# A change to a kernel

A Trainium2 kernel in Tile. Each change is traced through the code before it is run; then its result is given, and at the end why.

## The inputs

From the reference program:

~~~python
D_MODEL = 2048
BATCH = 1
SEQ = 256
DEPTH = 1
PLE_DIM = 256
R_HEADS = 16
R_HEAD = 64
R_WIDTH = R_HEADS * R_HEAD
DECAY_LORA = 64
AAA_LORA = 64
GATE_LORA = 160
R_GN_EPS = 64e-5
RWKV_COLS = 3 * R_WIDTH + DECAY_LORA + AAA_LORA + GATE_LORA
M_HEADS = 8
M_QK = 64
M_V = 128
M_WIDTH = M_HEADS * M_V
CONV_K = 4
CHUNK = 128
M_NORM_EPS = 1e-6
MLSTM_COLS = 2 * M_HEADS * M_QK + 2 * M_WIDTH + 2 * M_HEADS
GATE_COLS = 2 * D_MODEL
IN_COLS = RWKV_COLS + MLSTM_COLS + GATE_COLS
N_GROUPS = 4
EXPERTS_PER_GROUP = 8
N_EXPERTS = N_GROUPS * EXPERTS_PER_GROUP
TOP_K = 2
D_EXPERT = 512
MOE_BLOCK = 128
LN_EPS = 1e-5
ALPHA = (2 * DEPTH) ** 0.25
BETA = (8 * DEPTH) ** -0.25
kernel_name = 'hybrid_rwkv7_mlstm_hmoe_block'
F32 = jnp.float32
~~~

The reference program's inputs, by name, type and shape:

~~~text
x: float32 [1, 256, 2048]
p: float32 [1, 1, 256, 256]
w_in: float32 [1, 2048, 10544]
mu_shift: float32 [1, 3360]
w0: float32 [1, 1024]
w_w2: float32 [1, 64, 1024]
a0: float32 [1, 1024]
w_a2: float32 [1, 64, 1024]
w_g2: float32 [1, 160, 1024]
k_k: float32 [1, 1024]
k_a: float32 [1, 1024]
r_k: float32 [1, 16, 64]
lnx_w: float32 [1, 1024]
lnx_b: float32 [1, 1024]
conv_w: float32 [1, 4, 1024]
conv_b: float32 [1, 1024]
i_bias: float32 [1, 8]
f_bias: float32 [1, 8]
mh_w: float32 [1, 1024]
b_gate: float32 [1, 4096]
w_br: float32 [1, 1024, 2048]
w_bm: float32 [1, 1024, 2048]
w_out: float32 [1, 2048, 2048]
ln1_w: float32 [1, 2048]
ln1_b: float32 [1, 2048]
w_rg: float32 [1, 2048, 4]
b_rg: float32 [1, 4]
w_re: float32 [1, 2048, 32]
b_re: float32 [1, 32]
w_gate: float32 [1, 32, 2048, 512]
w_up: float32 [1, 32, 2048, 512]
w_down: float32 [1, 32, 512, 2048]
w_pg: float32 [1, 2048, 2048]
w_ple: float32 [1, 256, 2048]
ln2_w: float32 [1, 2048]
ln2_b: float32 [1, 2048]
~~~

## The kernel

This version passes the check below. Parts that the changes do not touch are left out, as marked.

~~~python
import math
from collections import deque
from contextlib import ExitStack, nullcontext
import numpy as np
import concourse.bass as bass
import concourse.tile as tile
from concourse import mybir
from concourse._compat import with_exitstack
FT = mybir.dt.float32
FR = mybir.dt.float32r
I32 = mybir.dt.int32
AF = mybir.ActivationFunctionType
# ... lines 13 to 16 left out
T = 256
NE = 32
# ... lines 19 to 28 left out
_CST = {}
_n = 0
for _name, _w in (("ident", 128), ("tris", 128), ("tri", 128), ("blk", 128), ("ones", 128),
                  ("io32", 32), ("eye32", 32), ("eye64", 64), ("nm1", 64), ("lv", 320), ("room", 64),
                  ("row4", 2), ("tile", 1), ("m64", 128)):
    _CST[_name] = _n
    _n += _w
NCST = _n
def _constants():
# ... lines 38 to 40 left out
    def put(name, a):
        c[:, _CST[name]:_CST[name] + a.shape[1]] = a
    put("ident", p == j)
    put("tri", p <= j)
    put("tris", p < j)
# ... lines 46 to 53 left out
    put("eye32", p % 32 == np.arange(32)[None, :])
# ... lines 55 to 57 left out
    return c
def _selectors():
    s = np.zeros((128, 8, 128), np.float32)
    for h in range(8):
        s[h::64, h, :] = 1.0
    return s.reshape(128, 1024)
PG_AT = (3, 4, 5, 7, 8, 11, 12, 14, 15, 16)
RANK = [0, 1, 22, 25, 15, 16, 10, 9, 12, 5, 17, 11, 7, 8, 20, 19, 13, 3, 18, 14, 2, 26, 23, 6, 28, 4, 27, 21, 29, 24,
        30, 31]
N_32, N_64, N_96 = 17, 9, 7
NPG = 206
AHEAD, FAR = 4, 10
SPARE = 12
SPARE_0 = 12
LN2_POOL = (0, 2, 4, 6)
LAST_N = 5
FILL = {0: 8, 4: 22, 8: 45, 9: 36, 11: 36, 12: 55, 16: 37, 17: 36, 19: 8, 23: 29}
SPARE_L = 5
HOOK_W = (-4, 2, 8, 14, 20, 26)
Y_LV = (2, 2, 1, 1, 1, 1, 1, 1, 1, 1)
Y_BA = 3
Y_END = (2, 2, 2, 1, 1, 1, 1, 1, 1, 1, 3, 1, 1, 1, 1, 1, 1)
Y_PRO = (1, 1, 1, 2, 1, 1, 2, 2, 1, 1, 1, 1, 1, 2, 1, 2)
ORDER = (("m", 0, 0, 1, 2), ("m", 1, 2), ("g", 0), ("m", 1, 0, 1), ("g", 1, 2, 3, 4), ("m", 2, 2, 0, 1), ("g", 5, 6),
         ("m", 3, 2), ("m", 3, 0, 1), ("g", 7, 8, 9, 10, 11, 12, 13, 14, 15))
def _carve(t, off, *dims, p0=0, p1=128):
    n = int(np.prod(dims))
    ap = t[p0:p1, off:off + n]
    if len(dims) > 1:
        names = "abcde"[:len(dims)]
        ap = ap.rearrange("p (%s) -> p %s" % (" ".join(names), " ".join(names)),
                          **{m: d for m, d in zip(names, dims)})
    return ap
@with_exitstack
def hybrid_block(ctx: ExitStack, tc: tile.TileContext, xt, xp, vec, cst, sel8, rows, ln1c, pt, w_lora, w_rkv, w_qk,
# ... lines 93 to 95 left out
    mm = pe.matmul
    sb = ctx.enter_context(tc.tile_pool(name="sb", bufs=1))
# ... lines 98 to 107 left out
    B = [big(i, FR if i in (2, 7, 8, 9, 11) else FT) for i in range(12)]
    M = sb.tile([128, 1024], FT, name="M")
    C = sb.tile([128, NCST - 128], FT, name="C")
# ... lines 111 to 116 left out
    def cst_(name, w=None, o=0):
        return C[:, _CST[name] + o:_CST[name] + o + (w or 128)]
    def v_(name, i):
        return V[:, _VEC[name] + i:_VEC[name] + i + 1]
    ident = cst_("ident")
# ... lines 122 to 136 left out
    lwt = _carve(M, 0, 512)
    lg1t = _carve(M, 512, 128)
    zl = _carve(M, 768, 256)
# ... lines 140 to 156 left out
    def issue(n, q_=sp):
        while state["dma"] < min(n, len(loads)):
            i = state["dma"]
            ncol, src = loads[i]
            dst = wraw[i % 4][:, :src.shape[1] * ncol].rearrange("p (k n) -> p k n", n=ncol)
            q_.dma_start(dst, src)
# ... lines 163 to 168 left out
        slots.append(tuple(_carve(t, o, 512) for t, o in at_))
        fits.append(ok)
        used.append(since)
    def split(n, now):
        while state["split"] < min(n, len(subs)):
# ... lines 174 to 184 left out
            src, (h, l) = wraw[d % 4][:, second * w:second * w + w], (a[:, :w] for a in slots[s_])
            act.activation(h, src, AF.Copy)
            dve.tensor_tensor(l, src, h.bitcast(FT), op=OP.subtract)
# ... lines 188 to 228 left out
    def run(hi):
        i = state["sub"]
        while i < len(subs) and subs[i][0] < hi:
# ... lines 232 to 242 left out
            first, last = k == 0, k + (2 if kind == "T" else 1) == nk
# ... lines 244 to 250 left out
            else:
                x = mv(k)
                mh, ml = x[:, 0], x[:, 1]
                def block(tb, mh=mh, ml=ml, h=h, l=l, first=first, last=last, o=pt_):
                    o, ts_ = o[:, tb, :], slice(tb * 128, tb * 128 + 128)
                    mm(o, mh[:, ts_], h, start=first, stop=False)
# ... lines 257 to 285 left out
    mid = _carve(K1, 3352, 8, 1)
# ... lines 287 to 300 left out
    sets = [{n: _carve(*h[n], *d) for n, d in dims.items()} for h in (homes_a, homes_b)]
# ... lines 302 to 306 left out
    def total(p_, dst=None):
        dst = tmp[0] if dst is None else dst
        n = dst.shape[1]
        act.activation(dst, p_[:, :n, 256:], AF.Copy)
        dve.tensor_tensor(dst, dst, p_[:, :n, :256], op=OP.add)
        return dst
    def total_slow(p_, dst=None):
        dst = tmp[0] if dst is None else dst
        n = dst.shape[1]
        act.activation(dst, p_[:, :n, 256:], AF.Copy)
        yield
        dve.tensor_tensor(dst, dst, p_[:, :n, :256], op=OP.add)
        yield
        return dst
    def shift_mix(dst, src, mu, omu):
        act.activation(dst, src, AF.Identity, bias=0.0, scale=omu)
        dve.scalar_tensor_tensor(dst[:, 1:], src[:, :255], mu, dst[:, 1:], op0=OP.mult, op1=OP.add)
    def shift_chunks(dst, src, mu, omu):
        s = src.rearrange("p (j n) -> p j n", n=64)
        act.activation(dst, s, AF.Identity, bias=0.0, scale=omu)
# ... lines 327 to 330 left out
    def evac_lora(u):
        def f(p_):
            if u == 0:
                t = total(p_)
# ... lines 335 to 338 left out
            total(p_, igfg[:, None, :])
# ... lines 340 to 346 left out
    def evac_mixed(g, w):
        name, lock, old = (("mu_r", "zr", g - 1), ("mu_k", "zr", g - 1), ("mu_v", "zv", g - 2))[w]
        dst = (zr, zk, zv[:, g % 2])[w]
        def f(p_):
            t = yield from total_slow(p_)
# ... lines 352 to 362 left out
    half = (slice(0, 64), slice(64, 128))
# ... lines 364 to 366 left out
    quarter = lambda p_, o=0: p_[:, o:o + 256].rearrange("p (j n) -> p j n", n=64)
    def opening(g):
        zvg = zv[:, g % 2]
        PR, bon, scal, BA, Tm, PT, vN, QK = (sets[g % 2][n] for n in ("PR", "bon", "scal", "BA", "Tm", "PT", "vN", "QK"))
        gg = [sets[g % 2]["gg%d" % c] for c in range(2)]
# ... lines 372 to 390 left out
        mm(pn, cst_("blk"), ss.rearrange("p c t -> p (c t)"), start=True, stop=True)
# ... lines 392 to 397 left out
        for c in range(2):
            act.activation(gg[c], pg[c][:, :256], AF.Copy)
# ... lines 400 to 402 left out
        dve.tensor_copy(mid, cs[:, :, 32:33])
        yield Y_PRO[3]
        act.activation(ss.rearrange("p c t -> p (c t)"), pn, AF.Sqrt)
        dve.tensor_tensor(cs, cs, mid.to_broadcast([128, 8, 65]), op=OP.subtract)
# ... lines 407 to 448 left out
        act.activation(vN.rearrange("p j n -> p (j n)"), pv, AF.Copy)
        for w, a in ((0, Q), (1, Kp)):
# ... lines 451 to 453 left out
            act.activation(QK[:, w].rearrange("p j n -> p (j n)"), pq[:, :384], AF.Copy)
        pb = bank()
        mm(pb, cst_("blk"), zr.rearrange("p c t -> p (c t)"), start=True, stop=True)
# ... lines 457 to 460 left out
        for tb in range(2):
            for i in range(2):
                j = 2 * tb + i
                for w, a in enumerate((Kp, Q)):
                    o = 256 * i + 128 * w
                    for c, q in quads:
                        mm(pBs[tb][q][half[c], o:o + 128].rearrange("p (w t) -> p w t", w=2), a[half[q], j, c, :],
                           PR[half[q], j, :, c, :], start=True, stop=True)
# ... lines 469 to 475 left out
        dve.tensor_tensor(G, BA[:, :, :, 2, :].rearrange("p q j n -> p j q n"),
                          cst_("nm1", 64)[:, None, None, :].to_broadcast([128, 4, 2, 64]), op=OP.mult)
        gf = G.rearrange("p j q n -> p (j q) n")
        dve.tensor_tensor(gf, gf, bc(cst_("eye64", 64), 8), op=OP.add)
# ... lines 480 to 483 left out
    def cross(s):
        for q in range(2):
            pool.tensor_copy(Gx[s][half[q]], Gd[s][half[1 - q], :, q])
    def closing(a, b):
        ends = [ending(g) for g in (a, b)]
        for k in range(11):
            X = bank(), bank()
            up, last = (sets[(k + i) % 2] for i in range(2))
            if k:
                for j in range(4):
                    for c, q in quads:
                        G = Gd[(k + 1) % 2][half[q], j, q, :] if c == q else Gx[(k + 1) % 2][half[q], j, :]
                        mm(X[q][half[c], 256 + 64 * j:320 + 64 * j], G, M1[half[q], c, j, :], start=True, stop=True)
            if k < 10:
                Tm, BA, Xs, vN = (up[n] for n in ("Tm", "BA", "Xs", "vN"))
                for j in range(4):
                    for c, q in quads:
                        mm(X[c][half[q], 64 * j:64 * j + 64], BA[half[c], q, j, 2, :], Tm[half[c], j, q, :], start=True,
                           stop=True)
                if k < 2:
                    px = bank()
                    for q in range(2):
                        for j in range(4):
                            for c in range(2):
                                o = 256 * q + 64 * j
                                mm(px[half[c], o:o + 64], BA[half[c], q, j, 0, :], vN[half[c], j, half[q]], start=True,
                                   stop=True)
                if k in (2, 3):
                    PR, PT, pp = up["PR"], up["PT"], bank()
# ... lines 513 to 515 left out
                    act.activation(PT.rearrange("p j n -> p (j n)"), pp[:, :384], AF.Copy)
                for c in range(2):
                    act.activation(M1[:, c], quarter(X[c]), AF.Copy, scale=-1.0)
                if k < 2:
                    act.activation(Xs.rearrange("p q j n -> p (q j n)"), px, AF.Copy)
            if k:
                Tm, lv = last["Tm"], bc(cst_("lv", 64, (k - 1) // 2 * 64).bitcast(I32), 4)
# ... lines 523 to 541 left out
    def ending(g):
        PR, bon, yN, ysq, Sj, IE, scal, mean, rstd, BA, Tm, UW, Xs, PT, vN, QK = (sets[g % 2][n] for n in (
            "PR", "bon", "yN", "ysq", "Sj", "IE", "scal", "mean", "rstd", "BA", "Tm", "UW", "Xs", "PT", "vN", "QK"))
        wait = iter(Y_END)
        P = (bank(), bank())
        for q in range(2):
            for j in range(4):
                for c in range(2):
                    mm(P[q][half[c], 64 * j:64 * j + 64], Tm[half[c], j, q, :], BA[half[c], q, j, 3, :], start=True,
                       stop=True)
            for j in range(3):
                for c in range(2):
                    o = 256 + 64 * j
                    mm(P[q][half[c], o:o + 64], Tm[half[c], j, q, :], QK[half[c], 0, j, half[q]], start=True,
                       stop=True)
        act.activation(UW[:, 0], P[0][:, :448], AF.Copy, scale=-1.0)
# ... lines 558 to 560 left out
        for j in range(3):
            for w in range(2):
                for c, q in quads:
                    o = 256 + 64 * j
                    lhs, rhs = ((QK[half[c], 1, j, half[q]], vN[half[c], j, half[q]]) if w == 0 else
                                (UW[half[c], q, o:o + 64], Xs[half[c], q, j, :]))
                    mm(P[c][half[q], 64 * j:64 * j + 64], lhs, rhs, start=w == 0, stop=w == 1)
        for j in (1, 2):
            for c, q in quads:
                o = 320 + 64 * j
                mm(P[c][half[q], o:o + 64], PT[half[c], j - 1, half[q]], UW[half[c], q, 256 + 64 * j:320 + 64 * j],
                   start=True, stop=True)
        for j in (1, 2, 3):
            for c, q in quads:
                o = 128 + 64 * j
                mm(P[c][half[q], o:o + 64], PT[half[c], j - 1, half[q]], UW[half[c], q, 64 * j:64 * j + 64],
# ... lines 577 to 580 left out
        for c in range(2):
            dve.tensor_tensor(IE[:, c], P[c][:, 384:].rearrange("p (j n) -> p j n", n=64),
                              bc(cst_("eye64", 64), 2), op=OP.add)
# ... lines 584 to 588 left out
        pick_I = lambda p_, j: [mm(p_[q][half[q], 256 + 64 * c:320 + 64 * c], IE[half[q], c, j - 1, :],
                                   Sj[half[q], c, j - 1, :], start=True, stop=True) for c in range(2) for q in range(2)]
        pick_I((P[0], P[0]), 1)
        for j in range(4):
            for w in range(2):
                for c, q in quads:
                    lhs, rhs = ((BA[half[c], q, j, 1, :], vN[half[c], j, half[q]]) if w == 0 else
                                (UW[half[c], q, 64 * j:64 * j + 64], Xs[half[c], q, j, :]))
                    mm(P[q][half[c ^ q], 64 * j:64 * j + 64], lhs, rhs, start=w == 0, stop=w == 1)
# ... lines 598 to 600 left out
        for q in range(2):
            act.activation(yN[:, :, q], quarter(P[q]), AF.Copy)
# ... lines 603 to 605 left out
        pick_y = lambda j: [mm(P[q][half[c ^ q], 64 * j - 64:64 * j], PR[half[q], j, 1, c, :], Sj[half[q], c, j - 1, :],
# ... lines 607 to 609 left out
        for c, q in quads:
            n = half[q]
# ... lines 612 to 634 left out
        py = bank()
# ... lines 636 to 639 left out
        for c, q in quads:
            act.activation(yT[half[q], c].rearrange("p (j n) -> p j n", j=4), pyc[half[q], c ^ q], AF.Identity,
                           scale=v_("lnx_w", 2 * g + c)[half[q]], bias=v_("lnx_b", 2 * g + c)[half[q]])
# ... lines 643 to 646 left out
        for c in range(2):
            dve.tensor_tensor(yT[:, c], yT[:, c], sets[g % 2]["gg%d" % c], op=OP.mult)
        yield next(wait)
        hi, lo_ = (yr[:, 2 * g:2 * g + 2, n] for n in range(2))
        act.activation(hi, yT, AF.Copy)
# ... lines 652 to 683 left out
    def evac_qk(u):
        w = u // 2
        dst = (qT, kT)[w]
        def f(p_):
            t = yield from total_slow(p_)
            while free["end"] < 3:
                yield
            for c in range(2):
                src, i = t[:, c], 2 * u + c
                d = dst[:, i % 4]
                act.activation(d, src, AF.Identity, scale=v_("cw3", i), bias=v_("conv_b", i))
                for j in range(1, 4):
                    if j == 2:
                        yield
                    dve.scalar_tensor_tensor(d[:, j:], src[:, :256 - j], v_("cw%d" % (3 - j), i), d[:, j:],
# ... lines 699 to 707 left out
    def evac_mv(w):
        def f(p_):
            while free["end"] < 3:
                yield
            for tb in range(2):
                act.activation(vm_[:, tb, 4 * w:4 * w + 4, :128], p_[:, tb].rearrange("p (h n) -> p h n", h=4),
                               AF.Copy)
# ... lines 715 to 720 left out
    def evac_o(u):
        def f(p_):
            while free["end"] < 3:
                yield
            t = yield from total_slow(p_, so[:, 2 * u:2 * u + 2])
# ... lines 726 to 730 left out
    def mlstm():
# ... lines 732 to 753 left out
        mm(pa[:, :8], cst_("tri"), lt1[:, 0], start=True, stop=True)
        mm(pa[:, 8:16], cst_("ones"), lt1[:, 0], start=True, stop=False)
        mm(pa[:, 8:16], cst_("tri"), lt1[:, 1], start=False, stop=True)
# ... lines 757 to 785 left out
        def masked(p):
            ed = ew[p % 2].rearrange("p i (a b) -> p i a b", b=128)[:, :, ::2, :]
            dve.tensor_tensor(ed, ed, cst_("tri")[:, None, None, :].to_broadcast([128, 2, 2, 128]), op=OP.mult)
# ... lines 789 to 812 left out
        def copy_out(p):
            for i, h in heads(p):
                for tb in range(2):
                    act.activation(hN[:, tb, h, :], pair(p, i)[:, tb, :128], AF.Copy, scale=den[:, i, tb:tb + 1])
# ... lines 817 to 862 left out
        for h2 in range(5):
# ... lines 864 to 882 left out
            act.activation(hi, yTm, AF.Copy)
            dve.tensor_tensor(lo_, yTm, hi.bitcast(FT), op=OP.subtract)
            yield 2
    def evac_gate(u):
        def f(p_):
            if u == 8:
                B[11] = big(11)
                gates.append(_carve(B[11], 0, 16, 256))
                homes.extend([(B[11], 2048, 2048), (C, _CST["eye64"], 512), (C, _CST["tri"], 256), (B[11], 512, 512)])
            t = yield from total_slow(p_, gates[u // 8][:, 2 * u % 16:2 * u % 16 + 2])
# ... lines 893 to 898 left out
    def evac_br(u):
        def f(p_):
            gt, t = gates[0][:, 2 * u:2 * u + 2], (yield from total_slow(p_))
            dve.scalar_tensor_tensor(gt, gt, 1.0, t, op0=OP.add, op1=OP.mult)
        return f
    def evac_bm(u):
        def f(p_):
            if u == 0:
                mix.extend(_carve(big(i, FR), 0, 8, 2, 256) for i in (4, 5))
                tmp[0] = M.rearrange("p (a t) -> p a t", t=256)[:, 0::3]
            t = yield from total_slow(p_)
# ... lines 910 to 915 left out
            act.activation(hi, gr, AF.Copy, scale=0.5)
# ... lines 917 to 930 left out
    def add_rows(u, tb, p_):
        x1, = xa
        o = slice(512 * u, 512 * u + 512)
        dve.scalar_tensor_tensor(x1[:, tb, o], x1[:, tb, o], ALPHA, p_[:, tb], op0=OP.mult, op1=OP.add)
    def so_far():
        cmb = _carve(rw, 612, 512)
        act.activation(cmb, held[0], AF.Copy)
        plg.append(bank2())
        for tb in range(2):
            for i, (o, n) in enumerate(((0, 32), (32, 4))):
                mm(plg[0][:, tb, o:o + n], cmb[:, 256 * i + 128 * tb:256 * i + 128 * tb + 128],
                   cst_("eye32", n, 32 - n), start=i == 0, stop=False)
    def close(p_, blocks):
        x1, = xa
        def turn_rows(tb):
# ... lines 946 to 948 left out
            act.activation(xrT()[:, 4:, tb * 128:tb * 128 + 128], pz.rearrange("p (k t) -> p k t", k=4), AF.Copy)
# ... lines 950 to 954 left out
        add_rows(3, 0, p_)
# ... lines 956 to 961 left out
        add_rows(3, 1, p_)
# ... lines 963 to 966 left out
    def evac_out(u):
        def f(p_):
# ... lines 969 to 971 left out
            for tb in range(2):
                add_rows(u, tb, p_)
# ... lines 974 to 977 left out
            for half in range(2):
                pz, k0 = held[1 + (2 * u + half) % 3], 4 * u + 2 * half
# ... lines 980 to 983 left out
                act.activation(fl(xrT()[:, k0 % 8:k0 % 8 + 2]), pz, AF.Copy)
# ... lines 985 to 991 left out
    def place(i):
        if wg_[i] is None:
            wg_[i] = big(i)
        return wg_[i]
    QS = (2, 1, 0, 3)
    seq = []
    for e in (*range(NE - 2), NE - 1):
        seq += [("gu", e, q) for q in QS]
        seq += [("pg", PG_AT.index(e), 0)] if e in PG_AT else []
        seq += [("dn", e, 0), ("dn", e, 1)]
    parts = ("gu", 0, 3)
# ... lines 1003 to 1016 left out
    idle, at = deque((9, 0, 1, 2, 3, 10, 4, 6, 5, 7)), {}
    sp_count = {}
    def load(key, n, x=None, q_=None):
        kind, e, q = key
        w, sp = place(n), q_ or nc.sync
        of = lambda a, i: a[e, i] if x is None else a[bass.ds(x, 1), i].rearrange("o p f -> (o p) f")
        if kind == "pg":
            sp.dma_start(w[:, :18 * NPG], w_pg[e])
        elif kind == "gu":
# ... lines 1026 to 1030 left out
    def fetch(n=99):
        n = min(n, len(idle), len(seq) - len(at))
        while n:
            keys, e = [], seq[len(at)][1]
            kind = seq[len(at)][0]
# ... lines 1036 to 1039 left out
            while n and len(at) < len(seq) and (seq[len(at)][0] == "pg") == (kind == "pg") and seq[len(at)][1] == e:
                key = seq[len(at)]
                at[key] = idle.popleft()
                keys.append(key)
                n -= 1
            with tc.If(sp_count[e][0] > 0) if cond else nullcontext():
                for key in keys:
                    load(key, at[key], sp_count[e][1] if cond else None)
    def refill(keys, last=False):
        if keys:
            was = dict(at), tuple(idle), dict(sp_count)
            release(*keys)
            fetch()
            if not last:
                for d, o in ((at, was[0]), (sp_count, was[2])):
# ... lines 1055 to 1060 left out
    def release(*keys):
        idle.extend(at[key] for key in keys)
# ... lines 1063 to 1095 left out
    at_step[next(i for i, (u, k, _) in enumerate(subs) if u == len(units) - 2 and k == 8)] = lambda: fetch(1)
    second = [u for u, (_, _, _, _, f) in enumerate(units) if f.__qualname__.split(".")[-3] == "evac_gate"][8]
    x_left = next(i for i, (u, k, _) in enumerate(subs) if u == n_in - 1 and k == 8)
# ... lines 1099 to 1101 left out
    ones_0, warm_0 = _carve(M, 768, 128), bank()
# ... lines 1103 to 1105 left out
    for i in range(FILL.get(0, 0)):
# ... lines 1107 to 1118 left out
    def part_x(k0, n=4):
        s, d = slice(k0, k0 + n), xm[k0 // 8][:, k0 % 8:k0 % 8 + n]
        act.activation(d[:, :, 0], xraw[:, s], AF.Copy)
        dve.tensor_tensor(d[:, :, 1], xraw[:, s], d[:, :, 0].bitcast(FT), op=OP.subtract)
    def small():
        act.dma_start(C, cst[:, :NCST - 128])
# ... lines 1125 to 1139 left out
    for s_ in sets:
# ... lines 1141 to 1147 left out
    ptT = _carve(M, 256, 2, 256)
# ... lines 1149 to 1158 left out
    def fold_sums():
        pz = bank()
        mm(pz[:, :36], cst_("ones"), wsum, start=True, stop=True)
        mm(pz[:, 64:100], cst_("ones"), bsum, start=True, stop=True)
        dve.tensor_copy(wsum, pz[:, :36])
        dve.tensor_tensor(brt, brt, pz[:, 64:100], op=OP.add)
        dve.tensor_tensor(bsum[:, :32], cst_("io32", 32), cst_("eye32", 32), op=OP.mult)
        dve.tensor_reduce(ec, bsum[:, :32], axis=AX.X, op=OP.add)
    below = _carve(V, 0, 8, 8)
    def put_below():
        io = cst_("io32", 8)
# ... lines 1170 to 1184 left out
    lgt = _carve(M, 0, 2, 36)
# ... lines 1186 to 1203 left out
    def turn_all():
        for k0 in range(0, 16, 2):
# ... lines 1206 to 1210 left out
            for j in range(2):
                src, w, b = pt_[:, j * 256:j * 256 + 256], lnc[:, 0, k0 + j:k0 + j + 1], lnc[:, 1, k0 + j:k0 + j + 1]
                if j:
                    dve.tensor_scalar(x1T[0][:, k0 + j], src, w, b, op0=OP.mult, op1=OP.add)
                else:
                    act.activation(x1T[0][:, k0 + j], src, AF.Identity, scale=w, bias=b)
        for k0 in range(0, 16, 4):
            for tb in range(2):
# ... lines 1219 to 1221 left out
                src = pt_.rearrange("t (k p) -> t k p", k=4)
                dst = acc[:, tb].rearrange("t (p k) -> t k p", k=16)[:, k0:k0 + 4, :]
                dve.scalar_tensor_tensor(dst, src, ALPHA, dst, op0=OP.mult, op1=OP.add)
    def ple(u):
        n = min(NPG, D - NPG * u)
        o = slice(NPG * u, NPG * u + n)
        w, wp = (_carve(place(at["pg", u, 0]), *a) for a in ((0, 16, NPG), (16 * NPG, 2, NPG)))
# ... lines 1229 to 1243 left out
        sg = _carve(flat(xgo[0]), 0, 2, NPG)[:, :, :n]
# ... lines 1245 to 1248 left out
    def rt(*dims):
        n = int(np.prod(dims))
        a = _carve(M, ro[0], *dims)
        ro[0] += n
        return a
    def better(src, n, count_):
        t = _carve(M, 136 - n, 2, n, n)
        dve.tensor_tensor(t, src[:, :, None, :].to_broadcast([128, 2, n, n]),
                          src[:, :, :, None].to_broadcast([128, 2, n, n]), op=OP.subtract)
# ... lines 1258 to 1262 left out
    lp, le = _carve(M, 72, 2, 4, 8), rt(2, 8)
# ... lines 1264 to 1278 left out
    for i in range(SPARE):
        mm(spare[:, :128], ident, cst_("ones"), start=True, stop=True)
    prk, pct = bank(), bank()
    fe = lambda a, tb: a[:, tb].rearrange("p g e -> p (g e)")
    mm(prk[:, :64], cst_("tris"), msel.rearrange("p s g e -> p (s g e)"), start=True, stop=False)
    mm(prk[:, 32:64], cst_("ones"), fe(msel, 0), start=False, stop=True)
    mm(pct[:, :32], cst_("ones"), fe(msel, 0), start=True, stop=False)
    mm(pct[:, :32], cst_("ones"), fe(msel, 1), start=False, stop=True)
# ... lines 1287 to 1290 left out
    hot0 = _carve(M, 0, 2, 128).rearrange("p s (e n) -> p s e n", e=4)
    def hot_first(e):
        dve.tensor_tensor(hot0[:, :, 2 + e], rnk.rearrange("p s g e -> p s (g e)")[:, :, e:e + 1].to_broadcast([128, 2, 32]),
                          cst_("io32", 32)[:, None, :].to_broadcast([128, 2, 32]), op=OP.is_equal)
# ... lines 1295 to 1325 left out
    turned, one = _carve(rq, 768, 512, p1=32), _carve(st, 160, 32)
# ... lines 1327 to 1329 left out
    def diagonal(dst, a):
        dve.tensor_tensor(kt, a, cst_("eye32", 32), op=OP.mult)
        dve.tensor_reduce(dst, kt, axis=AX.X, op=OP.add)
    def ranks():
        dve.scalar_tensor_tensor(key, counts, 64.0, cst_("io32", 32), op0=OP.mult, op1=OP.subtract)
# ... lines 1335 to 1337 left out
        dve.tensor_scalar(kt[:, :2], cst_("io32", 2), 0.0, 4.0e6, op0=OP.mult, op1=OP.add)
# ... lines 1339 to 1342 left out
        dve.tensor_scalar(key[:, :2], cst_("io32", 2), -1.0, 6.0e4, op0=OP.mult, op1=OP.add)
# ... lines 1344 to 1346 left out
        dve.tensor_scalar(perm, cst_("io32", 32), 1.0e4, rc, op0=OP.add, op1=OP.is_equal)
# ... lines 1348 to 1357 left out
    def sort_rows():
        pz = bank()
        for w, a in enumerate((rnk, wts)):
            for tb in range(2):
                pe.transpose(pz[:32, (2 * w + tb) * 128:(2 * w + tb) * 128 + 128], fe(a, tb), ident)
        act.activation(turned, pz[:32, :], AF.Copy)
    def sort():
        po = bank()
        for i in range(4):
            mm(po[:, 32 * i:32 * i + 32], turned[:, 128 * i:128 * i + 128], perm[:32], start=True, stop=True)
        for a, o in ((rnk, 0), (wts, 64)):
            dve.tensor_copy(a.rearrange("p s g e -> p (s g e)"), po[:, o:o + 64])
    xg = [_carve(B[11], 512 * n, 16, 32) for n in range(2)]
    yo_ = _carve(B[11], 1024, 512)
    SWT = _carve(B[11], 1792, 256)
    yq = _carve(B[11], 2048, 2048)
    OH = [_carve(M, 0, 2, 128), _carve(B[11], 1536, 2, 128)]
    hb = _carve(M, 768, 128)
    OHo = _carve(M, 896, 2, 32)
    OHn = _carve(M, 960, 2, 32)
    rsh = sm[:, 12:14]
    wsl, wsl2, wso = sm[:, 14:15], V1[:, 17:18], V1[:, 18:19]
    xgo = [_carve(C, _CST[n], 16, 32) for n in ("eye64", "tris")]
    hbo = [_carve(sm, 32, 128), _carve(V, 0, 128)]
    flat = lambda a: a.rearrange("p k s -> p (k s)")
    def hots(g):
        return OH[g % 2].rearrange("p s (e n) -> p s e n", e=4)
    def steps(g):
        return [(j, 4 * g - 2 + j) for j in range(4) if g or j > 1]
    def column(a, e):
        return a.rearrange("p s g e -> p s (g e)")[:, :, col(e)]
    def hot_quad(g):
# ... lines 1390 to 1397 stand in the diff
        for k in range(4):
            for j in range(4):
                o = (piece(4 * k + j, w).rearrange("p (a f) -> p a f", a=2) if ("gu", e, q) == parts else
# ... lines 1401 to 1406 stand in the diff
        dve.scalar_tensor_tensor(dst, dst, half, pu[:, 128:256], op0=OP.mult, op1=OP.mult)
    def turn_h(h, ph=None):
        ph = bank() if ph is None else ph
        pe.transpose(ph[:, :128], h, ident)
        act.activation(h, ph[:, :128], AF.Copy)
        return h
    def down(e, hT_, pd=None, cs=range(4), on=False):
        pd = bank() if pd is None else pd
        for c in cs:
            w = _carve(place(at["dn", e, c // 2]), 0, 2, 2048)
            for j in range(4):
                mm(pd[32 * j:32 * j + 32, :], hT_[:, 32 * c:32 * c + 32], w[:, c % 2, 512 * j:512 * j + 512],
                   start=c == 0 and not on, stop=c == 3)
        return pd
    def weigh_group(g):
        for j, e in steps(g):
            dve.tensor_tensor(hots(g)[:, :, j], hots(g)[:, :, j],
# ... lines 1424 to 1427 left out
        act.activation(SWT, pw[:, :256], AF.Copy)
    def scatter(p0=0, p1=128, fresh=False):
        for j in range(4):
            o = slice(512 * j, 512 * j + 512)
            for tb in range(2):
                pz = bank()
                mm(pz, SWT[p0:p1, tb * 128:tb * 128 + 128], yq[p0:p1, o], start=True, stop=True)
                if fresh:
                    dve.tensor_copy(acc[:, tb, o], pz)
                else:
                    dve.tensor_tensor(acc[:, tb, o], acc[:, tb, o], pz, op=OP.add)
    def hot(dst, e, base, n):
        dve.tensor_scalar(rsh, column(rnk, e), float(-base), None, op0=OP.add)
        for tb in range(2):
# ... lines 1442 to 1448 stand in the diff
        for tb in range(2):
# ... lines 1450 to 1455 stand in the diff
    def turned_to(dst, pz, i=slice(0, 4)):
        n = i.stop - i.start
        w, b = (lnc[:, m].rearrange("p (j i) -> p i j", i=4)[:, i, :, None].to_broadcast([128, n, 4, 32])
                for m in range(2))
        d = dst.rearrange("p (j i) s -> p i j s", i=4)[:, i]
        dve.tensor_tensor(d, pz.rearrange("p (i j s) -> p i j s", i=4, s=32)[:, i], w, op=OP.mult)
        dve.tensor_tensor(d, d, b, op=OP.add)
    def turn(yo, dst):
        pz = bank()
        for i in range(4):
            pe.transpose(pz[:, 128 * i:128 * i + 128], yo[:, 128 * i:128 * i + 128], ident)
        turned_to(dst, pz)
    def first_rows(dst):
        oh, rk = hots(0)[:, :, 2], ranks()
        o = lambda i, j=0: slice(512 * j + 128 * i, 512 * j + 128 * i + 128)
        def picked(i):
            pz = bank()
            for tb in range(2):
                for j in range(4):
                    mm(pz[32 * j:32 * j + 32, o(i)], oh[:, tb, :], x1[:, tb, o(i, j)], start=tb == 0, stop=tb == 1)
            act.activation(yo_[:, o(i)], pz[:, o(i)], AF.Copy)
        def laid(i):
            pt_ = bank()
            pe.transpose(pt_[:, o(i)], yo_[:, o(i)], ident)
            turned_to(dst, pt_, slice(i, i + 1))
        next(rk)
        picked(QS[0])
        picked(QS[1])
        laid(QS[0])
        for n in range(4):
            if n < 2:
                picked(QS[n + 2])
            if n < 3:
                laid(QS[n + 1])
# ... lines 1490 to 1494 left out
    def gather_over(e, base, dst):
        hot(OHo, e, base, 1)
        turn(pick(OHo), dst)
    def filling(e, pu):
        for i in range(FILL.get(e, 0)):
            mm(pu[:32, 384:385], cst_("ones", 32)[:32], cst_("ones", 1)[:32], start=True, stop=True)
    def hot_over(e, base, r, at=512):
        oh = _carve(r, at, 2, 128)
        hot(oh, e, base, 4)
        return oh.bitcast(FT)
    def turn_over(e, oh, ws, pw=None):
        pw = bank() if pw is None else pw
        for tb in range(2):
            pe.transpose(pw[:, tb * 128:tb * 128 + 128], oh[:, tb], ident)
        for tb in range(2):
            mm(pw[:, 256:257], oh[:, tb], column(wts, e)[:, tb:tb + 1], start=tb == 0, stop=tb == 1)
        dve.tensor_copy(ws, pw[:, 256:257])
        return pw
    def put_over(pw, r):
        act.activation(_carve(r, 1024, 256), pw[:, :256], AF.Copy)
    def weights_over(e, base, r):
        put_over(turn_over(e, hot_over(e, base, r), wsl), r)
    def split_over(pd, ws, yh, yl):
        act.activation(yh, pd, AF.Copy, scale=ws)
        dve.scalar_tensor_tensor(yl, pd, ws, yh.bitcast(FT), op0=OP.mult, op1=OP.subtract)
    def scatter_over(pd, r, zs, ws=wsl, *more):
        sets = [(_carve(r, 1024, 256), _carve(r, 0, 512), _carve(r, 512, 512)), *more]
        if pd is not None:
            split_over(pd, ws, *sets[0][1:])
        steps_ = [(o, y) for o, *ys in sets for y in ys]
        for tb in range(2):
            pz = [bank() if z is None else z for z in zs[4 * tb:4 * tb + 4]]
            for i, (oht, y) in enumerate(steps_):
                for j, z in enumerate(pz):
                    q = slice(32 * j, 32 * j + 32)
                    mm(z, oht[q, tb * 128:tb * 128 + 128], y[q], start=i == 0, stop=i == len(steps_) - 1)
            for j, z in enumerate(pz):
                o = slice(512 * j, 512 * j + 512)
                dve.tensor_tensor(acc[:, tb, o], acc[:, tb, o], z, op=OP.add)
    def rest(e, c, base, n, x):
        if base < T:
            with tc.If(c > base):
                gather_over(e, base, xgo[0])
                pu = bank()
                for q in QS:
                    at["gu", e, q] = n
                    load(("gu", e, q), n, x)
                    up_part(e, q, xgo[0], pu[:, :256])
                glu(pu, hbo[0])
                r, pd = passing(FR), bank2()[:, 0]
                turn_h(hbo[0])
                for q in range(2):
                    at["dn", e, q] = n
                    load(("dn", e, q), n, x)
                    down(e, hbo[0], pd, range(2 * q, 2 * q + 2))
# ... lines 1550 to 1558 left out
    lr = flat(xgo[0])
    lj = _carve(yq, 512, 2, 512)
    same = flat(xgo[1])[:, :128]
    statz = _carve(flat(xgo[1]), 128, 2, 4, 6)
    oh_l = OH[0]
    ar = _carve(M, 256, 512)
    wrow, idx = V1[:, 3:4], V1[:, 4:5].bitcast(I32)
    mvj, dj, sj, mrow, rrow, stj = V1[:, 5:7], V1[:, 7:8], V1[:, 8:9], V1[:, 9:10], V1[:, 10:11], V1[:, 11:17]
    def last_ready():
# ... lines 1568 to 1570 left out
        dve.tensor_copy(same.rearrange("p (j n) -> p j n", j=4),
                        cst_("eye32", 32)[:, None, :].to_broadcast([128, 4, 32]))
    def spread_rows(ln2):
        r = passing(FR)
        rh, rl, sel = _carve(r, 0, 512), _carve(r, 512, 512), _carve(r, 1024, 2, 128)
        act.activation(rh, lr, AF.Copy)
        dve.tensor_tensor(rl, lr, rh.bitcast(FT), op=OP.subtract)
        dve.tensor_copy(sel, cst_("eye32", 2)[:, :, None].to_broadcast([128, 2, 128]))
        for j in range(4):
            n = slice(32 * j, 32 * j + 2)
            for i in range(2):
# ... lines 1582 to 1584 left out
                act.activation(ln2[:, i, 512 * j:512 * j + 512], pz, AF.Copy)
    s1z, s2z, piv, dz = (_carve(M, o, n) for o, n in ((256, 4), (260, 4), (264, 1), (265, 1)))
    def last_scatter(junk):
        for j in range(4):
            o = slice(512 * j, 512 * j + 512)
            for tb in (1, 0):
# ... lines 1591 to 1595 left out
                else:
                    act.activation(junk[:, o], z, AF.Copy, accum_out=s1z[:, j:j + 1])
                    if j == 0:
                        act.activation(piv, s1z[:, :1], AF.Copy, scale=-1.0 / 512)
# ... lines 1600 to 1608 left out
    def norm_all(ln2, ob, summed=False):
# ... lines 1610 to 1622 left out
        for tb in range(2):
            for u in range(4):
# ... lines 1625 to 1627 left out
                if 4 * tb + u in LN2_POOL:
                    act.activation(z, z, AF.Copy, scale=mv[:, tb, 1:2])
# ... lines 1630 to 1635 left out
    def rows_ready():
# ... lines 1637 to 1639 left out
        for tb in range(2):
            mm(pw[:, 1:2], oh_l[:, tb, :], cst_("row4", 1, tb), start=tb == 0, stop=tb == 1)
        dve.tensor_scalar(wrow, pw[:, :1], 0.5, None, op0=OP.mult)
        dve.tensor_tensor(idx, pw[:, 1:2], cst_("tile", 1), op=OP.add)
    def rows_out(pd):
        z = _carve(passing(), 0, 512)
        dve.bn_stats(stj, pd)
        dve.bn_aggr(mvj, stj)
        pz = bank()
        mm(pz[:, :1], same, mvj[:, :1], start=True, stop=True)
        dve.scalar_tensor_tensor(dj, pz[:, :1], -0.25, mvj[:, :1], op0=OP.mult, op1=OP.add)
        dve.scalar_tensor_tensor(sj, dj, dj, mvj[:, 1:2], op0=OP.mult, op1=OP.add)
        mm(pz[:, 1:2], same, sj, start=True, stop=True)
        dve.tensor_scalar(mrow, pz[:, :1], 0.25, None, op0=OP.mult)
        act.activation(rrow, pz[:, 1:2], AF.Sqrt, scale=0.25, bias=eps_l)
        dve.scalar_tensor_tensor(z, pd, mrow, lj[:, 0], op0=OP.subtract, op1=OP.mult)
        dve.reciprocal(rrow, rrow)
        dve.scalar_tensor_tensor(z, z, rrow, lj[:, 1], op0=OP.mult, op1=OP.add)
        pool.indirect_dma_start(out=out.rearrange("t (j n) -> (t j) n", j=4),
                                out_offset=bass.IndirectOffsetOnAxis(ap=idx, axis=0), in_=z, in_offset=None,
                                bounds_check=4 * T - 1, oob_is_err=False)
    def next_over(e):
        hot(OHo, e, 32, 1)
        hot(OHn, e, 64, 1)
    def rare(places, c):
        e = NE - 2
        oh = _carve(flat(xgo[1]), 176, 2, 128)
        with tc.If(c > 0, label="rare"):
            x = which(e, ENG.Pool)
            keys = [("gu", e, q) for q in QS] + [("dn", e, q) for q in range(2)]
            at.update({key: places[t % 2] for t, key in enumerate(keys)})
            hot(oh, e, 0, 4)
            turn(pick(oh[:, :, :32]), xgo[0])
            pu = bank()
            for q in QS:
                load(("gu", e, q), at["gu", e, q], x, pool)
                up_part(e, q, xgo[0], pu[:, :256])
            glu(pu, hbo[0])
            turn_h(hbo[0])
            dve.tensor_tensor(oh, oh, column(wts, e)[:, :, None].to_broadcast([128, 2, 128]), op=OP.mult)
            pw, pd = bank(), bank2()[:, 0]
            for tb in range(2):
                pe.transpose(pw[:, tb * 128:tb * 128 + 128], oh[:, tb, :], ident)
            act.activation(SWT, pw[:, :256], AF.Copy)
            for q in range(2):
                load(("dn", e, q), at["dn", e, q], x, pool)
                down(e, hbo[0], pd, range(2 * q, 2 * q + 2))
            act.activation(ar, pd, AF.Copy)
            for tb in range(2):
                for j in range(4):
                    q, o, pz = slice(32 * j, 32 * j + 32), slice(512 * j, 512 * j + 512), bank()
                    mm(pz, SWT[q, tb * 128:tb * 128 + 128], ar[q], start=True, stop=True)
                    dve.tensor_tensor(acc[:, tb, o], acc[:, tb, o], pz, op=OP.add)
            for key in keys:
                del at[key]
    rows_0 = first_rows(xg[0])
    ln2 = None
    CE = (ENG.PE, ENG.Activation, ENG.DVE)
    for e in range(NE - 2):
        g, i = (e + 2) // 4, (e + 2) % 4
# ... lines 1700 to 1725 stand in the diff
                pick(OHo, None, flat(xgo[0]))
                own(QS[0])
                turn(flat(xgo[0]), xgo[0])
                own(QS[1])
                oh = hot_over(e, 32, r)
                if more:
                    with tc.If(c > 64, label=f"more{e}") as two_sets:
# ... lines 1733 to 1739 stand in the diff
                        sets(pu1)
                        refill(back)
                else:
# ... lines 1743 to 1763 stand in the diff
                    largest()
# ... lines 1765 to 1772 stand in the diff
            if e == 0:
                turn_h(hb)
# ... lines 1775 to 1782 stand in the diff
        if e == 2:
            x_at = idle.popleft()
            x1T.append(_carve(place(x_at), 0, 16, 256))
            acc = _carve(place(idle.popleft()), 0, 2, 2048)
        if e == 0:
            release(("dn", e, 0), ("dn", e, 1))
        fetch()
        over_next = 1 < nxt < NE - 1 and RANK[nxt] < N_32
        if over_next:
            cn = count(nxt, engines=CE + (ENG.SP,))
            tc.mark_branch_hint_location(f"up{nxt}", cn > 32, engines=(ENG.PE,))
        if e == NE - 6:
            cr = count(NE - 2, engines=CE + (ENG.Pool,))
            tc.mark_branch_hint_location("rare", cr > 0, engines=(ENG.PE,))
        turn(yo_, xg[(e + 1) % 2])
        if over_next:
            next_over(nxt)
        if i == 0:
            scatter(64 if g == 1 else 0, fresh=g == 1)
        if e == 3:
            turn_all()
        if e in PG_AT:
            ple(PG_AT.index(e))
        if e == NE - 6:
            hot(oh_l, NE - 1, 0, 4)
# ... lines 1808 to 1810 left out
        if e == NE - 4:
            ln2, ob = (_carve(place(n), 0, 2, 2048) for n in late)
            rows_ready()
            spread_rows(ln2)
        if nxt == NE - 1:
            weigh_group(g)
        if e:
            pd = down(e, hb)
        for j in range(4):
            act.activation(yq[32 * i:32 * i + 32, 512 * j:512 * j + 512], pd[32 * j:32 * j + 32, :], AF.Copy)
        if i == 3 and nxt < NE - 1:
            weigh_group(g)
        done = [("dn", e, 0), ("dn", e, 1)]
        if over:
            with tc.If(c > 32) as few:
                zs = [pu[:, 0], pu[:, 1]] + [None] * 6
                if more:
                    y2, oht2 = flat(xgo[0]), yo_[:, :256]
                    oh2 = _carve(flat(xgo[1]), 0, 2, 128)
                    hot(oh2, e, 64, 4)
                    pd = down(e, hbo[0])
                    split_over(pd, wso, _carve(r, 0, 512), _carve(r, 512, 512))
                    with tc.If(c < 65) as one_set:
                        refill(done)
# ... lines 1835 to 1841 stand in the diff
                        scatter_over(None, r, zs, wso, (oht2, y2))
                else:
                    pd = down(e, hbo[0])
                    refill(done)
                    scatter_over(pd, r, zs, wso)
            with few.Else():
                refill(done, True)
        elif e:
            release(*done)
            fetch()
        if over_next:
            c = cn
# ... lines 1854 to 1859 left out
    up_part(e, QS[0], xg[0], pul)
    next(na)
    for q in QS[1:]:
        up_part(e, q, xg[0], pul)
    for _ in range(LAST_N):
        next(na)
    pick(oh_l[:, :, :32], acc, False, pd)
    glu(pul, hb, wrow)
    act.activation(sm[:, 15:16], one_c, AF.Sqrt)
    warm = bank()
    for i in range(2 * SPARE_L):
        if i == SPARE_L:
            turn_h(hb)
        mm(warm[:, :128], ident, cst_("ones"), start=True, stop=True)
# ... lines 1874 to 1877 left out
    act.activation(dz, _carve(place(at["dn", e, 1]), 0, 1), AF.Copy)
    for tb in range(2):
        act.dma_start(out[tb * 128:tb * 128 + 128, :], ob[:, tb])
    down(e, hb, pd, on=True)
    rows_out(pd)
    with tc.If(load_most() > 96, label="far"):
# ... lines 1884 to 1889 left out
        pick(oh_l[:, :, :32], acc, False, pd)
        rows_out(down(NE - 1, hb, pd, on=True))
def _layout(i):
# ... lines 1893 to 1896 left out
    tiles = lambda w, c: A(np.stack([kp(w[:, o:o + c], w.shape[0] // 128) for o in range(0, w.shape[1], c)]))
# ... lines 1898 to 1942 left out
    gu = np.stack([f(n).reshape(NE, 128, 4, 4, 512).transpose(0, 1, 3, 2, 4) for n in ("w_gate", "w_up")], 4)
    gu = gu.transpose(0, 2, 1, 3, 4, 5).reshape(NE, 4, 128, 4096)
    gu[0, 3] = gu[0, 3].reshape(128, 4, 2, 4, 128).transpose(0, 1, 3, 2, 4).reshape(128, 4096)
    a["w_gate"], a["w_up"] = A(gu[:, :2]), A(gu[:, 2:])
# ... lines 1947 to 1956 left out
def kernel(**inputs):
# ... lines 1958 to 1969 left out
    for i, (shape, dtype) in enumerate(_OUTS):
# ... lines 1971 to 1977 left out
~~~

## The check

Each version is built for the chip and then run in the instruction-level simulator with its race detector on. The run must end, and the outputs must be finite and agree with the reference within bounds. A version can fail by a data race, a semaphore race, a deadlock, NaN or inf, wrong values, a read of memory that it has not written, or a refusal by the build. The simulator fills memory that was never written with NaN and refuses most reads of bytes that still belong to an earlier tile. Tile gives a tile its slot at its first write; tiles of one tag take their slots in the order in which the code first writes them, while other ready work may be reordered; a deadlock over slots is found when the kernel is built.

## Change 1, to the kernel above

~~~diff
--- before.py
+++ after.py
@@ -1390,8 +1390,8 @@
         for j, e in steps(g):
             dve.tensor_tensor(hots(g)[:, :, j], column(rnk, e)[:, :, None].to_broadcast([128, 2, 32]),
                               cst_("io32", 32)[:, None, :].to_broadcast([128, 2, 32]), op=OP.is_equal)
-    def first(e, pz=None):
-        return pick(hots((e + 2) // 4)[:, :, (e + 2) % 4], pz=pz)
+    def first(e, pz=None, mid=None):
+        return pick(hots((e + 2) // 4)[:, :, (e + 2) % 4], pz=pz, mid=mid)
     def up_part(e, q, xs, pu):
         n = at.get(("gu", e, q))
         w = n if n is None else place(n)
@@ -1401,6 +1401,23 @@
                      _carve(w, 0, 4, 2, 512)[:, k, :, 128 * j:128 * j + 128])
                 mm(pu[32 * j:32 * j + 32].rearrange("p (a f) -> p a f", a=2), xs[:, 4 * k + q, :], o,
                    start=q == QS[0] and k == 0, stop=q == QS[-1] and k == 3)
+    def up_wide(e, q, xs, pu):
+        w = _carve(place(at["gu", e, q]), 0, 4, 2, 512)
+        for k in range(4):
+            for h in range(2):
+                n = 32 * (2 * h + k % 2)
+                mm(pu[n:n + 32].rearrange("p (a f) -> p a f", a=2), xs[:, 4 * k + q, :],
+                   w[:, k, :, 256 * h:256 * h + 256], start=q == QS[0] and k < 2, stop=q == QS[-1] and k > 1)
+    def parted(pu, part):
+        act.activation(part[:, :256], pu[:, :256], AF.Copy)
+        dve.tensor_copy(part[:, 256:], pu[:, 256:])
+    def folded(pu, part, dst):
+        for a in range(2):
+            for c in range(2):
+                for h, n in enumerate(half):
+                    o, f = 128 * a + 32 * (2 * h + c), 256 * a + 128 * c
+                    mm(pu[:, o:o + 32], part[n, f:f + 128], cst_("eye32", 32)[n], start=True, stop=True)
+        glu(pu, dst)
     def glu(pu, dst, half=0.5):
         act.activation(dst, pu[:, :128], AF.Tanh, scale=0.5)
         dve.scalar_tensor_tensor(dst, dst, 1.0, pu[:, :128], op0=OP.add, op1=OP.mult)
@@ -1442,7 +1459,7 @@
             dve.tensor_scalar(dst[:, tb, :].rearrange("p (j n) -> p j n", j=n),
                               cst_("io32", 32)[:, None, :].to_broadcast([128, n, 32]), rsh[:, tb:tb + 1], None,
                               op0=OP.is_equal)
-    def pick(oh, src=None, yo=None, pz=None):
+    def pick(oh, src=None, yo=None, pz=None, mid=None):
         src = x1 if src is None else src
         yo = yo_ if yo is None else yo
         pz = bank() if pz is None else pz
@@ -1450,6 +1467,8 @@
             for j in range(4):
                 mm(pz[32 * j:32 * j + 32, :], oh[:, tb, :], src[:, tb, 512 * j:512 * j + 512], start=tb == 0,
                    stop=tb == 1 and yo is not False)
+        if mid:
+            mid()
         if yo is not False:
             act.activation(yo, pz, AF.Copy)
         return yo
@@ -1700,26 +1719,31 @@
         over, more = e > 1 and RANK[e] < N_32, e > 1 and RANK[e] < N_64
         nxt = e + 1 if e < NE - 3 else NE - 1
         pu = bank2()
-        pu0, pu1 = (pu[:, n, :256] for n in range(2))
+        pu0, pu1 = (pu[:, n] for n in range(2))
+        up = up_wide if e else lambda e, q, xs, p_: up_part(e, q, xs, p_[:, :256])
+        def own_done(pz=None):
+            parted(pu0, yo_)
+            first(nxt, pz, lambda: folded(pu0, yo_, hb))
         if over:
             pu2 = bank2()
-            pz, ph = pu2[:, 1], pu[:, 0, 256:384]
+            pz = pu2[:, 1]
             r = passing(FR)
             back = [("gu", e, q) for q in QS]
             if i == 3 and nxt < NE - 1:
                 hot_quad(g + 1)
-            own = lambda q: up_part(e, q, xg[e % 2], pu0)
+            own = lambda q: up(e, q, xg[e % 2], pu0)
             def sets(*pus):
                 for q in QS:
                     if q in QS[1 + len(pus):]:
                         own(q)
                     if q == QS[-1]:
-                        glu(pu0, hb)
-                        first(nxt, pz)
+                        own_done(pz)
                     for n, p_ in enumerate(pus):
-                        up_part(e, q, xgo[n], p_)
+                        up(e, q, xgo[n], p_)
+                        if q == QS[-1]:
+                            parted(p_, flat(xgo[n]))
                 for n, p_ in enumerate(pus):
-                    glu(p_, hbo[n])
+                    folded(p_, flat(xgo[n]), hbo[n])
             with tc.If(c > 32, label=f"up{e}") as few:
                 if more:
                     tc.mark_branch_hint_location(f"more{e}", c > 64, engines=(ENG.PE,))
@@ -1733,7 +1757,7 @@
                         pick(OHn, None, flat(xgo[1]))
                         own(QS[2])
                         turn(flat(xgo[1]), xgo[1])
-                        sets(pu1, pu2[:, 0, :256])
+                        sets(pu1, pu2[:, 0])
                         refill(back)
                         filling(e, pu2[:, 0])
                     with two_sets.Else():
@@ -1743,21 +1767,17 @@
                     sets(pu1)
                     refill(back)
                     filling(e, pu2[:, 0])
-                turn_h(hb, ph)
                 put_over(turn_over(e, oh, wso), r)
-                turn_h(hbo[0])
             with few.Else():
                 for q in QS:
                     own(q)
-                glu(pu0, hb)
-                first(nxt, pz)
-                turn_h(hb, ph)
+                own_done(pz)
                 refill(back, True)
         else:
             for q in QS:
                 if e == 0:
                     next(rows_0)
-                up_part(e, q, xg[e % 2], pu0)
+                up(e, q, xg[e % 2], pu0)
                 if e == 0 and q == QS[1]:
                     put_order()
                     expert_weights()
@@ -1765,8 +1785,8 @@
                 if e == 0 and q == QS[2]:
                     next(rows_0, None)
                     sort_rows()
-            glu(pu0, hb)
             if e == 0:
+                glu(pu0, hb)
                 sort()
             if i == 3 and nxt < NE - 1:
                 hot_quad(g + 1)
@@ -1775,8 +1795,7 @@
                 pd = down(e, hb)
                 first(nxt)
             else:
-                first(nxt)
-                turn_h(hb)
+                own_done()
             release(*(("gu", e, q) for q in (QS if e else QS[:3])))
         if e == NE - 5:
             late = idle.popleft(), idle.popleft()
@@ -1835,7 +1854,7 @@
                         scatter_over(None, r, zs, wso)
                     with one_set.Else():
                         turn_over(e, oh2, wsl2, pu2[:, 1])
-                        down(e, turn_h(hbo[1]), pu2[:, 0])
+                        down(e, hbo[1], pu2[:, 0])
                         refill(done)
                         act.activation(oht2, pu2[:, 1, :256], AF.Copy)
                         act.activation(y2, pu2[:, 0], AF.Copy, scale=wsl2)
~~~

### Trace

1. Hunks, in order.
- `first` and `pick` gain `mid`, called between the pick matmuls and the copy `yo <- pz`.
- New `up_wide`: writes a full bank `pu[n:n+32]`, n = 32(2h + k%2), from `w[:, k, :, 256h:256h+256]`.
- New `parted`: ScalarE copies `pu[:, :256]`, VectorE copies `pu[:, 256:]`, into SBUF `part`.
- New `folded`: 8 matmuls from `part[n, ...]` and `eye32[n]` into `pu[:, o:o+32]`, then `glu`.
- `pu0, pu1` become whole banks; `own_done` uses `yo_` as `part`; `ph` goes.
- `sets` uses `flat(xgo[n])` as `part`; the second set gets all of `pu2[:, 0]`.
- `turn_h` goes for `hb` (e > 0), `hbo[0]`, `hbo[1]`; e = 0 keeps `up_part`, `glu`, `turn_h`.

2. `up_wide` flags. Output is 32 partitions × 512 fp32, one bank, legal. For q = QS[0] = 2:
- k=0: h=0 gives n=0, h=1 gives n=64, both start.
- k=1: n=32 and n=96, both start.
- k=2: n=0, 64; k=3: n=32, 96; these accumulate.
Each quadrant gets exactly one start, on its first write. The Trainium skill, "PSUM — Partial Sum Buffer", states that a first matmul clears the bits only of the bank × quadrants it writes, so the four groups are independent. For q = 1, 0 nothing starts; for q = 3, k = 2, 3 stop all four. The contraction is 128 partitions, so these are column tiles only.

3. Contents after `up_wide`. Partition 64h + 32·par + s holds token s, the partial sum over k of parity par. Column 256a + c' holds feature 256h + c' of gate (a=0) or up (a=1). The weight layout (4, 2, 512) is the one `up_part` carves. The special `parts` layout is ("gu", 0, 3), and e = 0 still goes through `up_part`.

4. `folded` arithmetic. lhsT is `part[n, f:f+128]`, K = 64 partitions, M = 128. rhs is `eye32[n]`, 64 × 32, where `p % 32 == s` is one for both parities, so the two partial sums add. The output at partition f', column 128a + 32(2h+c) + s is feature 256h + 128c + f'. `down` reads `hT_[:, 32*c:32*c+32]` as feature chunk c = 0..3, which equals 2h + c. `glu` takes gate at `[:128]` and up at `[128:256]`. The result is already transposed, so dropping `turn_h` is consistent. `half` is the outer pair of slices; the `half` in `glu` and `evac_out` is local. `eye32` starts at column 672 of C; `xgo[0]` covers 704..1215 and `xgo[1]` 128..639, so it survives.

5. `parted`: does ScalarE reading columns 0..255 collide with VectorE reading 256..511 of one bank? It would if they overlapped in time. Tile serializes any pair of two different engines on one bank within a tensor, and both reads are of `pu`. The destinations `part[:, :256]` and `part[:, 256:]` are disjoint. Closed by that tracking.

6. `yo_` as scratch. Order in `own_done`: `parted` writes `yo_`, pick matmuls write `pz`, `folded` reads `yo_`, then `act.activation(yo, pz, AF.Copy)` overwrites it. The earlier reader, `turn(yo_, xg[(e+1)%2])`, and the `oht2` use belong to the previous trip. Tile tracks these read and write dependencies. `turn` later reads the picked rows, as before. In `sets`, `parted(p_, flat(xgo[n]))` comes after the last `up(e, q, xgo[n], p_)` at q = 3, so the tokens are consumed first. `oh2` and `y2` overwrite `xgo` only after `folded`.

7. `folded` writes back into `pu`. Each matmul starts and stops alone on disjoint columns, so cleared bits harm nothing. The write over columns 0..255 waits for the `parted` reads, and also depends on them through `part`.

8. Row tiles in `folded`. The loop run by hand:
- a=0, c=0: h=0, operands on partitions 0..63, o=0; h=1, partitions 64..127, o=64.
- a=0, c=1: h=0, o=32; h=1, o=96.
- a=1: o = 128, 192, 160, 224, alternating the same way.
The Trainium skill, "TensorE: Matmul & The Clock Gate", states that the row tile follows the operands' start partition, and that matmuls in distinct row groups run concurrently, a few ns apart. So h=0 is row tile 0 and h=1 is row tile 64. Both outputs are `pu[:, o:o+32]`: all 128 partitions, all four quadrants, one bank.

9. Does anything order neighbouring matmuls? The columns are disjoint. Both read data ready since `parted`, so no wait falls between them. Tile gives two TensorE instructions queue order only, which does not suffice across row tiles. The PSUM page states that two TensorE writes from different row tiles of one tiling mode into one bank × quadrant raise the collision error at 4 or more fp32 columns; here each writes 32. No printed line separates the pair.

10. In these places the passing code keeps row tiles apart by bank: `pBs[tb][q]` is indexed by the operand half q, `X[c]` by the operand half c, and `scatter_over` gives each 32-row slice its own `z`. `folded` sends both halves to one `pu`. The contrast supports step 8 but is not needed for it.

11. When is it met? e = 0 does not call `folded`. For e = 1, `over` needs e > 1, so the plain branch runs and `own_done()` calls `folded(pu0, yo_, hb)` unconditionally. The conflict arises there on every input, and again for each later e.

12. Remaining places. `filling(e, pu2[:, 0])` writes column 384 with a start, after `folded`; `glu` reads columns 0..255 of that bank in the two-set case, a cross-engine pair that Tile serializes. In the plain branch `first(nxt, None, ...)` takes `bank()` while `pu` stays live for `folded`; the pool sizes are left out, so slot pressure cannot be counted. Before the change `pu` was read by `glu` ahead of that pick, so its life grows by one pick. The dtypes of `B[11]` (through `big(11)`) and `C` are plain fp32, a matching operand pair. No SBUF tile is added.

13. Weighing. The indices, flags and layouts give correct values, and the scratch reuse of `yo_` and `xgo` is ordered. The one fault is in `folded`: back-to-back matmuls from row tiles 0 and 64 write the same bank and quadrants with no wait. It is certain on every schedule from e = 1. A slot deadlock at build is possible only through unseen pool sizes and ranks below it. The forecast is a PSUM bank conflict, reported as a data race.

Verdict before the run: it fails with a data race (chance of passing: 12 in 100).

### Result

The version failed with a data race.

~~~text
PsumBankConflict: PSUM bank conflict (core 0): PE WRITE(dps_7870) and the earlier PE WRITE(dps_7870) both use PSUM bank 6, partitions 0-31, and nothing orders them: the earlier instruction is PE instruction #5275 and engine PE is only synchronized with PE instructions through #5266. PSUM collision: two Tensor Engine matmuls from different row tiles (stationary operands at SBUF partitions 0 and 64, tiling mode 64x128) write the same PSUM bank quadrant (partitions 0-127 and 0-127) without ordering. The PE array runs different row tiles of one tiling mode concurrently; on trn2 this is NRT error 1004 (PSUM_COLLISION) at 4 or more fp32 columns per matmul and silently wrong sums at 1-2 columns.
Prior Instruction I-7918 :  PE Matmult wait:S[DVE_49]>=1115 out=[dt.float32@dps_7870_set:[[1024, 128], [1, 32]]] in=[dt.float32@C_79_set+672:[[1219, 64], [1, 32]], dt.float32@B11_3373_set+1024:[[4096, 64], [1, 128]]] start_tensor_calc=True stop_tensor_calc=True tile_size=(64, 128) tile_position=(0, 0) 
Current Instruction I-7919 :  PE Matmult out=[dt.float32@dps_7870_set+64:[[1024, 128], [1, 32]]] in=[dt.float32@C_79_set+78688:[[1219, 64], [1, 32]], dt.float32@B11_3373_set+263168:[[4096, 64], [1, 128]]] start_tensor_calc=True stop_tensor_calc=True tile_size=(64, 128) tile_position=(64, 0) 
~~~

## Trying a fix

Steps 8 and 9 found this: I-7918 at tile position (0, 0) and I-7919 at (64, 0) are `folded`'s h=0 and h=1 matmuls, writing columns 0 and 64 of `dps_7870`, bank 6. A repair has to contract all 128 partitions, selecting halves through `ident`.

~~~diff
--- before.py
+++ after.py
@@ -1415,7 +1415,8 @@
         for a in range(2):
             for c in range(2):
-                for h, n in enumerate(half):
-                    o, f = 128 * a + 32 * (2 * h + c), 256 * a + 128 * c
-                    mm(pu[:, o:o + 32], part[n, f:f + 128], cst_("eye32", 32)[n], start=True, stop=True)
+                o, f = pu[:, 128 * a:128 * a + 128].rearrange("p (h c s) -> p c h s", h=2, c=2), 256 * a + 128 * c
+                for r in range(2):
+                    mm(o[:, c], part[:, f:f + 128], ident.rearrange("p (h r s) -> p r h s", h=2, r=2)[:, r],
+                       start=r == 0, stop=r == 1)
         glu(pu, dst)
     def glu(pu, dst, half=0.5):
~~~

Every matmul of `folded` now spans all 128 rows, so no two row tiles meet in a bank. Output column 64h + 32c + s sums partitions 64h + s and 64h + 32 + s, as before, in eight matmuls. `part` is fully written and `ident` at columns 0 to 127 of C lies outside both `xgo` ranges. The strided three-dimensional views are a small risk; the longer life of `pu` under unseen pool sizes is the larger one. Chance of passing: 85 in 100.

The patched version passed the check.

The run confirms that full-height matmuls in `folded` remove the conflict, in the simulator only; the patched version was not run on a chip. The patch cures the fault: each `folded` matmul now uses all the rows of the array. The folded layout and the dropped `turn_h` calls stay. "A repair has to contract all 128 partitions" is too strong: giving each row tile its own bank would also cure it. The pass does not prove each hunk alone.

## Why change 1 failed

The rule comes from the message and from the Trainium skill, "PSUM — Partial Sum Buffer": unordered writes from different row tiles of one tiling mode into one bank × quadrant collide. At 4 or more fp32 columns trn2 returns error 1004; these write 32, so a chip would be harmed too (not run). Before the change, `up_part` and `turn_h` took operands over all 128 partitions, so their matmuls formed no pair of row tiles.

The trace in hindsight. Steps 8 and 9 hold and decided the case. The message's 672 confirms step 4's column for `eye32`. The `+1024` into `B11` is `yo_`, so the call came through `own_done`; the message names no expert, so step 11's e = 1 is likely, not shown.

Step 12 rested on left-out lines for pool sizes and for the dtype of `big(11)`. The kernel built and ran, so no slot deadlock arose, and both operands print as float32. The patched version keeps `up_wide`, `parted` and the scratch reuse, and its pass supports steps 2, 3, 5 and 6 and the output layout of step 4, in the simulator only. It does not test step 4's sum through `eye32`, which the patch replaced with `ident`.

To carry over. When a change adds matmuls whose operands are partition slices starting at different partitions, list the PSUM bank and quadrants each one writes. Different row tiles of one tiling mode must not write the same quadrants of one bank with no wait or explicit drain between them. Different banks, different quadrants, a real wait, or a single contraction over all the partitions each remove the conflict; disjoint columns of one bank do not separate them.
